# A change to a kernel

A Trainium2 kernel in raw Bass. Each change is traced through the code before it is run; then its result is given, and at the end why.

## The inputs

From the reference program:

~~~python
D_MODEL = 1024
BATCH = 1
SEQ = 1024
DEPTH = 2
DEC_BATCH = 8
DEC_SEQ = 8
PAST_LEN = 8192
PAGE_SIZE = 128
N_EVEN = (DEPTH + 1) // 2
N_ODD = DEPTH // 2
HG_HEADS = 4
HG_KDIM = 128
HG_VDIM = D_MODEL // 2 // HG_HEADS
HG_QDIM = HG_HEADS * HG_KDIM
HG_WIDTH = HG_HEADS * HG_VDIM
MLA_HEADS = 4
QK_NOPE = 128
QK_ROPE = 64
V_HEAD = 128
Q_LORA = 384
KV_LORA = 256
LAT_DIM = KV_LORA + QK_ROPE
MLA_WIDTH = MLA_HEADS * V_HEAD
MLA_SCALE = (QK_NOPE + QK_ROPE) ** -0.5
ROPE_THETA = 10000.0
Q_BLOCK = 128
NEG_BIG = -1e30
TINY = 1e-30
GLA_HEADS = 4
GLA_KEY = D_MODEL // 2
GLA_VAL = D_MODEL
GLA_HK = GLA_KEY // GLA_HEADS
GLA_HV = GLA_VAL // GLA_HEADS
GATE_RANK = 16
GATE_TAU = 16.0
D_FF = 4 * D_MODEL
CHUNK = 64
EPS = 1e-6
EVEN_SPLIT = [HG_QDIM, HG_QDIM, HG_WIDTH, HG_WIDTH, Q_LORA, KV_LORA, QK_ROPE]
EVEN_COLS = sum(EVEN_SPLIT)
ODD_SPLIT = [GLA_KEY, GLA_KEY, GLA_VAL, GLA_VAL, GATE_RANK]
ODD_COLS = sum(ODD_SPLIT)
kernel_name = 'hybrid_hgrn2_mla_gla_decode_step'
~~~

The reference program's inputs, by name, type and shape:

~~~text
x_prompt: float32 [1, 1024, 1024]
x_sample: float32 [8, 8, 1024]
cache_mla: float32 [1, 640, 128, 320]
state_hgrn: float32 [1, 8, 4, 128, 128]
state_gla: float32 [1, 8, 4, 128, 256]
page_table: int32 [8, 64]
norm_mix: float32 [2, 1024]
norm_mlp: float32 [2, 1024]
norm_final: float32 [1024]
w_in_even: float32 [1, 1024, 2752]
lower_bounds: float32 [1, 512]
hgrn_norm: float32 [1, 128]
q_norm: float32 [1, 384]
w_uq: float32 [1, 384, 768]
kv_norm: float32 [1, 256]
w_uk: float32 [1, 4, 256, 128]
w_uv: float32 [1, 4, 256, 128]
w_out_even: float32 [1, 1024, 1024]
w_in_odd: float32 [1, 1024, 3088]
w_alpha2: float32 [1, 16, 512]
b_alpha: float32 [1, 512]
gla_norm: float32 [1, 256]
w_out_odd: float32 [1, 1024, 1024]
w_up: float32 [2, 1024, 4096]
w_down: float32 [2, 4096, 1024]
~~~

## The kernel

This version passes the check below. Parts that the changes do not touch are left out, as marked.

~~~python
import math
from contextlib import ExitStack
import numpy as np
import concourse.bass as bass
from concourse import mybir
F32 = mybir.dt.float32
F32R = mybir.dt.float32r
I32 = mybir.dt.int32
ACT = mybir.ActivationFunctionType
ALU = mybir.AluOpType
AX = mybir.AxisListType
P = 128
D = 1024
KD = D // P
SEQ = 1024
NB, TS = 8, 8
NS = NB * TS
T = SEQ + NS
HEADS = 4
# ... lines 20 to 24 left out
Q_LORA, KV_LORA, ROPE = 384, 256, 64
LAT = KV_LORA + ROPE
PAGES = 64
# ... lines 28 to 33 left out
LEVELS = [1, 2, 4, 8, 16, 32, 64]
Z_Q, Z_F, Z_I, Z_G, Z_CQ, Z_CKV, Z_KR = 0, 512, 1024, 1536, 2048, 2432, 2688
# ... lines 36 to 49 left out
    def sb(self, name, shape, dt=F32):
        return self.stack.enter_context(self.nc.sbuf_tensor(f"{self.name}_{name}", shape, dt))
# ... lines 52 to 55 left out
    def ps(self, name, shape, dt=F32):
        return self.stack.enter_context(self.nc.psum_tensor(f"{self.name}_{name}", shape, dt))
    def sem(self, name):
        self.sems.append(self.nc.alloc_semaphore(f"{self.name}_{name}"))
        return self.sems[-1]
# ... lines 61 to 196 left out
    def __init__(self, s, K, sq, own=None):
        self.K, self.sq, self.own = K, sq, own
# ... lines 199 to 229 left out
        self.K, self.sq = K, sq
# ... lines 231 to 283 left out
    for step in range(KD + LAG):
# ... lines 285 to 303 left out
def mlp_stage(nc, K, name, norm, w_up, w_down, following):
    PAIRS, HALF = FF // (2 * P), T // 2
    C = HALF // 2
    N = len(PRODUCTS)
    at = {p: n for n, p in enumerate(PRODUCTS)}
    BLOCKS, GROUPS = PAIRS // 2, KD // 2
    UNITS = BLOCKS * GROUPS
# ... lines 311 to 317 left out
    STEPS_UP = len(UP)
    DOWN = [(v, p) for v in range(UNITS) for p in PRODUCTS]
    STEPS = STEPS_UP + len(DOWN)
# ... lines 321 to 327 left out
    with Stage(nc, name) as s:
# ... lines 329 to 331 left out
        sums = s.sb("sums", [P, 2, 4 * P])
# ... lines 333 to 388 left out
        def slot(i):
            if i < STEPS_UP:
                return slot_of_cut(cut(i))
            k = (i - STEPS_UP) % SLOTS_DOWN
            return [w[:, k // 2, (k % 2) * 2 * P:(k % 2 + 1) * 2 * P].rearrange("p (k n) -> p k n", n=P) for w in (w_hi, w_lo)]
# ... lines 394 to 426 left out
        FIRST_FORMS = {1: (0, 0), 2: (1, 0), 3: (1, 1), B12: (0, 1)}
# ... lines 428 to 687 left out
        def _(dve):
# ... lines 689 to 692 left out
            def x_low(p):
                n = place[p]
                for kt in range(4):
                    dve.wait_ge(xhi_done, 4 * HIGHS.index(p) + kt + 1)
                    if p in FIRST_FORMS:
                        odd, half = FIRST_FORMS[p]
# ... lines 699 to 714 left out
            def form(p, kt):
# ... lines 716 to 842 left out
        def _(pe):
# ... lines 844 to 917 left out
            for v, p in DOWN:
# ... lines 919 to 921 left out
                of, q = {1: (v - 2, 4), 2: (v - 1, 2), 6: (v, 1), 5: (v - 1, 3), 7: (v, 6), 3: (v, 5), 4: (v, 7)}[p]
# ... lines 923 to 937 left out
def even_stage(nc, K, M, following):
    GROUPS = [("q", i) for i in range(HEADS)] + [("cq", i) for i in range(3)] + [("ckv", i) for i in range(2)] + [("kr", 0)]
# ... lines 940 to 942 left out
    at = {name: g for g, name in enumerate(GROUPS)}
# ... lines 944 to 949 left out
    with Stage(nc, "even") as s:
# ... lines 951 to 953 left out
        bank = [[s.ps(f"bank{i}{c}", [P, 512]) for c in range(NC)] for i in range(2)]
# ... lines 955 to 960 left out
        sums = [K.xT[:, 6, :], K.xT[:, 7, :]]
# ... lines 962 to 967 left out
        M.z_stored = [16 * len(STORED[i::2]) for i in range(2)]
# ... lines 969 to 974 left out
        LATENTS = dict(q=(0, 3, Q_LORA, norm_q), kv=(3, 2, KV_LORA, norm_kv))
# ... lines 976 to 1014 left out
        def _(act):
# ... lines 1016 to 1024 left out
            def squares(n, name):
                slot, count, _, _ = LATENTS[name]
# ... lines 1027 to 1066 left out
        def _(dve):
# ... lines 1068 to 1099 left out
            def normalise(n, name):
                slot, count, _, weight = LATENTS[name]
# ... lines 1102 to 1162 left out
def latent_stage(nc, K, M):
# ... lines 1164 to 1177 left out
    at = {name: n for n, (name, _) in enumerate(USES)}
# ... lines 1179 to 1183 left out
    with Stage(nc, "latent") as s:
# ... lines 1185 to 1191 left out
        filled, read_act, read_dve = s.sem("filled"), s.sem("read_act"), s.sem("read_dve")
# ... lines 1193 to 1196 left out
        hq, logf, hk, sig = (K.xT[:, i, :] for i in (M.HQ, M.LOGF, M.HK, M.SIG))
        block = s.block()
        x_rot = [M.qpe[:, 0, :], M.qpe[:, 1, :], M.kpe]
        def bank_of(name):
            return ring[at[name] % RB]
# ... lines 1202 to 1223 left out
        def _(pe):
# ... lines 1225 to 1247 left out
            for n in range(8):
                h, side = n // 2, n % 2
# ... lines 1250 to 1382 left out
def prompt_attention_stage(nc, K, M):
# ... lines 1384 to 1391 left out
    with Stage(nc, "pattn") as s:
# ... lines 1393 to 1397 left out
        S = [s.ps(f"S{i}", [P, SEQ]) for i in range(2)]
# ... lines 1399 to 1401 left out
        scored, masked, topped, ntopped = s.sem("scored"), s.sem("masked"), s.sem("topped"), s.sem("ntopped")
# ... lines 1403 to 1406 left out
        pages, unit = s.sb("pages", [P, NB * PAGES], I32), s.sb("unit", [P, 1])
        table_in, index_made, starts_in, q_silu, clamped = (s.sem(n) for n in (
# ... lines 1409 to 1423 left out
        def _(pool):
            parts = M.index.shape[1] * P // pages.shape[1] // 8
            pool.wait_ge(table_in, 32)
            for n in range(parts):
                of = slice(32 * n, 32 * n + 32)
# ... lines 1429 to 1434 left out
            hq = K.xT[:, M.HQ, :]
# ... lines 1436 to 1441 left out
        def _(dve):
# ... lines 1443 to 1465 left out
            def running_sum():
                logf = K.xT[:, M.LOGF, :]
# ... lines 1468 to 1514 left out
        def _(pe):
            def score(n):
# ... lines 1517 to 1526 left out
                for c, (k0, kn) in enumerate(chunks):
                    side = own if not wide(n) else c
                    of = slice(ROPE * side, ROPE * side + ROPE)
# ... lines 1530 to 1534 left out
                last.then_inc(scored, 1)
# ... lines 1536 to 1564 left out
            keep_running(pe, K, S[0], 5)
def even_mix_stage(nc, K, M):
    Q = HEADS * TS
    GR, BL = 4, 4
    STEPS = NB * PAGES // (GR * BL)
    PER = STEPS // NB
# ... lines 1571 to 1578 stand in the diff
    C = SEQ // P
    L, LS, UC = len(LEVELS) + 1, 4, 4
    SLOTS = 2 * STEPS // HEADS
    LEAD = 4
# ... lines 1583 to 1585 left out
    def banks_in_order():
        uses = [(("k", 0, u), "D" if u in DVE_UNITS else "A") for u in range(UNITS)]
# ... lines 1588 to 1602 left out
        for step in range(STEPS):
# ... lines 1604 to 1611 left out
    at = {name: n for n, (name, _) in enumerate(USES)}
# ... lines 1613 to 1616 left out
            copies[reader] += 1
            copied_at[name] = copies[reader]
    def sigmoids_at(step):
# ... lines 1620 to 1626 stand in the diff
        p, pT = s.sb("p", [P, 512]), s.sb("pT", [P, BL, P])
        gm, nm, alpha, gsum = (s.sb(n, [P, STEPS]) for n in ("gm", "nm", "alpha", "gsum"))
        nm_new = s.sb("nm_new", [Q, NB])
        newmask = p[0:Q, :].rearrange("q (b t) -> q b t", b=NB)
        sn = pT[0:Q, :, :].rearrange("q n t -> q (n t)").rearrange("q (b t) -> q b t", b=NB)
        hq, logf, hk, hb, soft, q_dec = (K.xT[:, i, :] for i in (M.HQ, M.LOGF, M.HK, M.HB, 4, 5))
        x = [K.xT[:, 6, :], K.xT[:, 7, :]]
        gate_sig, ho = x
        dec = s.sb("dec", [P, 2, T])
        sq, rstd = dec[:, 0, :], dec[:, 1, :]
        vg = s.sb("vg", [P, T])
        k_tok, v_tok = s.sb("k_tok", [P, C + 1, P]), s.sb("v_tok", [P, C + 1, P])
        a = s.sb("a", [P, C + 1, P])
        state, s0 = s.sb("state", [P, C, P]), s.sb("s0", [P, NB, P])
        v_own = s.sb("v_own", [NS, NB, P])
        levels, starts, own = s.sb("levels", [P, L, P], I32), s.sb("starts", [P, T]), s.sb("own", [NS, NB])
        last_dec = s.sb("last_dec", [P, C + NB])
        w_norm, lb = s.sb("w_norm", [P, 1]), M.lb
        KB = [s.ps(f"KB{i}", [P, 512]) for i in range(KT)]
# ... lines 1646 to 1652 stand in the diff
        scored, gm_made, topped, expd, rescaled = (s.sem(n) for n in ("scored", "gm_made", "topped", "expd", "rescaled"))
        valued, gathered = s.sem("valued"), s.sem("gathered")
        sn_made, sn_masked, sn_topped, nm_made, pn_made = (s.sem(n) for n in (
            "sn_made", "sn_masked", "sn_topped", "nm_made", "pn_made"))
        h_const, h_norm, f_in, q_in, v_in, gate_in, s0_in = (s.sem(n) for n in (
            "h_const", "h_norm", "f_in", "q_in", "v_in", "gate_in", "s0_in"))
        ho_stored, s0_stored, state_stored, row_back = (s.sem(n) for n in ("ho_stored", "s0_stored", "state_stored", "row_back"))
# ... lines 1660 to 1662 left out
        q_silu, q_ready, logged, clamped, b_made, k_diff, expb_out, k_decay = (s.sem(n) for n in (
            "q_silu", "q_ready", "logged", "clamped", "b_made", "k_diff", "expb_out", "k_decay"))
        q_dec_made, k_dec_made, diffed, decayed, x_made, paired, a_out = (s.sem(n) for n in (
            "q_dec_made", "k_dec_made", "diffed", "decayed", "x_made", "paired", "a_out"))
        s_made, h_valued, h_o_out, rstd_out, own_made, us_out = (s.sem(n) for n in (
            "s_made", "h_valued", "h_o_out", "rstd_out", "own_made", "us_out"))
        gate_made, normed, final, last_made = (s.sem(n) for n in ("gate_made", "normed", "final", "last_made"))
        s.take_over(M.o_stored)
        block = s.block()
        def row(base, h):
            return slice(base + h * P, base + (h + 1) * P)
        def half(ap, m, second):
            n = ap.shape[-1]
# ... lines 1676 to 1679 left out
        def ring_slot(i):
            return M.lat[:, i, :] if i < M.AHEAD else lat[:, i - M.AHEAD, :]
        def latents(step, j):
# ... lines 1683 to 1688 stand in the diff
            kind, h, n = name if len(name) == 3 else (*name, 0)
            if kind == "U":
                return s_made, C * h + UC * n + UC
            if kind == "S":
                return us_out, 2 * h + n + 1
# ... lines 1694 to 1734 stand in the diff
            sp.wait_ge(diffed, 7 * HEADS)
            sp.wait_ge(ho_stored, 16 * (HEADS - 1))
            for h in range(HEADS - 1):
                sp.dma_start(K.xT[:, h, :], K.mix[row(0, h), :]).then_inc(row_back, 16)
            for h, free in enumerate((None, None, (h_valued, 2 * HEADS), (gate_made, HEADS))):
                if free is not None:
                    sp.wait_ge(*free)
                sp.dma_start(K.xT[:, 3 + h, 0:SEQ], K.mix[row(4 * P, h), 0:SEQ]).then_inc(row_back, 16)
            store_s0(HEADS - 1)
            sp.wait_ge(state_stored, 16 * HEADS)
            sp.wait_ge(s0_stored, 16 * HEADS)
            sp.wait_ge(row_back, 16 * (2 * HEADS - 1))
        @block.gpsimd
        def _(pool):
            with nc.allow_non_contiguous_dma(reason="norm weights, once"):
                pool.dma_start(w_norm[:], K.hgrn_norm[0].rearrange("(c p) -> p c", p=P)).then_inc(h_norm, 16)
            def fetch(step):
                for j in range(GR):
                    g = step * GR + j
                    pool.indirect_dma_start(ring_slot(g % RING), None, cached_rows(K),
                                            bass.IndirectOffsetOnAxis(ap=index[:, g:g + 1], axis=0)).then_inc(lat_in[g % RING], 16)
            def prepare_q(h):
                pool.wait_ge(q_sig, h)
                pool.tensor_tensor(hq, hq, soft, ALU.mult).then_inc(q_silu, 1)
                pool.wait_ge(q_silu, h)
                pool.tensor_scalar(hq, hq, P ** -0.5, None, ALU.mult).then_inc(q_ready, 1)
            def difference(h, n):
                if n == 0:
                    if h:
                        pool.wait_ge(b_made, h)
                        pool.wait_ge(*filled(("m", h - 1, NC - 1)))
                if n == 1 and h:
                    pool.wait_ge(normed, h)
                if n >= 2:
                    pool.wait_ge(x_made, 7 * h + n - 1)
# ... lines 1770 to 1774 left out
            def own_values(h):
                pool.wait_ge(*emptied(("v", h, 2)))
                if h:
                    pool.wait_ge(*filled(("S", h - 1, 1)))
                pool.tensor_tensor(v_own[:], v_tok[0:NS, C:C + 1, :].broadcast_to([NS, NB, P]),
                                   own[:].unsqueeze(2).broadcast_to([NS, NB, P]), ALU.mult).then_inc(own_made, 1)
            def gate_silu(h):
                pool.wait_ge(gate_sigged, h + 1)
                pool.tensor_tensor(vg[:], vg[:], gate_sig, ALU.mult).then_inc(gate_made, 1)
            def slot(n):
                for h in range(HEADS):
                    own_slot = n + LEAD - SLOTS * h
                    if own_slot == -1 and h:
                        prepare_q(h)
                    if 4 <= own_slot <= 10:
                        difference(h, own_slot - 4)
                    if own_slot == 11:
                        own_values(h)
                    if own_slot == 14:
                        gate_silu(h)
# ... lines 1795 to 1802 left out
            for step in range(STEPS):
                slot(2 * step)
                if step and step + 2 < STEPS:
                    pool.wait_ge(valued, step)
                    fetch(step + 2)
                slot(2 * step + 1)
        @block.tensor
        def _(pe):
            def bank(name):
                if at[name] >= KT:
                    pe.wait_ge(*emptied(USES[at[name] - KT][0]))
# ... lines 1814 to 1841 stand in the diff
                pe.wait_ge(expd, step + 1)
                for n in range(BL):
                    end = pe.transpose(b[:, n * P:(n + 1) * P], p[:, n * P:(n + 1) * P], K.ident[:])
# ... lines 1845 to 1850 stand in the diff
                    if 2 * (step + 1) == SLOTS * h + 16 - LEAD:
                        pe.wait_ge(h_o_out, h + 1)
                    if h and 2 * (step + 1) == SLOTS * h + 4 - LEAD:
                        pe.wait_ge(a_out, L * h + 1)
                for r in range(BL):
                    for j in range(GR):
                        end = pe.matmul(O[j * Q:(j + 1) * Q, 0:KV_LORA], pT[:, place[r], j * Q:(j + 1) * Q],
                                        latents(step, j)[:, r * LAT:r * LAT + KV_LORA], start=(r == 0), stop=(r == BL - 1))
# ... lines 1859 to 1867 left out
            def level(h, li):
# ... lines 1869 to 1874 left out
                else:
                    pe.wait_ge(x_made, 7 * h + li)
                    pe.wait_ge(a_out, L * h + li)
# ... lines 1878 to 1886 left out
                end.then_inc(paired, 1)
# ... lines 1888 to 1924 left out
            def slot(n):
                for h in range(HEADS):
                    own_slot = n + LEAD - SLOTS * h
                    if own_slot == first_level_at(h):
                        level(h, 0)
                    if 7 <= own_slot <= 13:
                        level(h, own_slot - 6)
                    if own_slot == VALUES_AT:
                        pe.wait_ge(v_in, 16 * h + 16)
                        turn_tokens(h, "v", vg)
                    if own_slot == 9:
                        pe.wait_ge(k_dec_made, h + 1)
                        turn_tokens(h, "d", soft)
                    if own_slot == 11:
                        chunk_states(h, 0)
                    if own_slot == 13:
                        chunk_states(h, 1)
                    if own_slot == 15:
                        head_values(h)
                    if own_slot == 17:
                        head_end(h)
            for b in range(NB):
                for c, w in ((0, P), (1, P), (2, ROPE)):
                    k = M.ckv_new[:, c, :] if c < 2 else M.kpe_new[0:ROPE, :]
                    end = pe.matmul(S[0:Q, b * NS:(b + 1) * NS], M.qs[0:w, c, b, :, :].rearrange("p h t -> p (h t)"), k,
                                    start=(c == 0), stop=(c == 2))
            end.then_inc(sn_made, 1)
            for u in range(UNITS):
                turn_keys(0, u)
            pe.wait_ge(q_made, 9)
            pe.wait_ge(sn_masked, 1)
            for step in range(STEPS):
                later = step + 1 < STEPS
                score(step)
                slot(2 * step)
# ... lines 1960 to 1966 left out
                if later:
                    for u in range(2, UNITS):
                        turn_keys(step + 1, u)
                slot(2 * step + 1)
            turn_p(STEPS - 1)
            value(STEPS - 1)
        @block.scalar
        def _(act):
            def copy_keys(step, u):
# ... lines 1976 to 1982 stand in the diff
                    act.wait_ge(*filled(("p", step - 1)))
                sums = den if step % PER == 0 else gsum
                act.activation(p[:], S[:], ACT.Exp, bias=nm[:, step:step + 1], scale=SCALE,
# ... lines 1986 to 1989 left out
            def copy_p(step):
                act.wait_ge(*filled(("p", step)))
# ... lines 1992 to 1995 left out
                act.activation(pT[:].rearrange("p n q -> p (n q)"), bank_of(("p", step))[:], ACT.Copy).then_inc(read_act, 1)
            def sigmoids(h):
                if h:
                    act.wait_ge(f_in, 16 * h)
                if h:
                    act.wait_ge(x_made, 7 * h)
                    act.wait_ge(k_dec_made, h)
                    act.wait_ge(paired, L * (h - 1) + 1)
                    act.wait_ge(*filled(("d", h - 1, 2)))
                act.activation(hk, logf, ACT.Sigmoid, scale=-1.0).then_inc(k_sig, 1)
                if h:
                    act.wait_ge(q_in, 16 * h)
                act.activation(soft, hq, ACT.Sigmoid).then_inc(q_sig, 1)
                act.wait_ge(k_sig, h)
                act.activation(logf, logf, ACT.Sigmoid).then_inc(f_sig, 1)
            def gate_sigmoid(h):
                act.wait_ge(gate_in, 16 * h + 16)
                act.wait_ge(paired, L * h + L)
                act.activation(gate_sig, vg[:], ACT.Sigmoid).then_inc(gate_sigged, 1)
            def log_gate(h):
                act.wait_ge(f_clamped, h)
                act.activation(logf, logf, ACT.Ln).then_inc(logged, 1)
            def decay_forms(h):
                if h:
                    act.wait_ge(b_made, h)
# ... lines 2021 to 2064 left out
            def slot(n):
                for h in range(HEADS):
                    own_slot = n + LEAD - SLOTS * h
                    if own_slot == 16:
                        head_out(h)
                    if own_slot == 14:
                        gate_sigmoid(h)
                    if own_slot == 1 and h:
                        log_gate(h)
                    if own_slot == 4:
                        decay_forms(h)
                    if own_slot == 5:
                        key_decay(h)
                    if own_slot == VALUES_AT:
                        copy_values(h)
                    if own_slot == 9:
                        copy_decayed_keys(h)
                    if 5 <= own_slot <= 11:
                        decays(h, own_slot - 5)
                for h in range(HEADS):
                    own_slot = n + LEAD - SLOTS * h
                    if own_slot == 17:
                        mean_logs(h)
                    if own_slot == 18:
                        root(h)
            def shift(form, to, chunk, frm):
                act.activation(q[to:to + ROPE, form, :, :],
                               M.qs[frm:frm + ROPE, chunk, :, :, :].rearrange("p b h t -> p b (h t)"), ACT.Copy).then_inc(q_made, 1)
            def after_copies(n):
                for h in range(1, HEADS):
                    if n + LEAD - SLOTS * h == -2:
                        sigmoids(h)
            shift(2, 0, 2, 0)
            shift(3, ROPE, 0, 0)
            shift(4, 0, 0, ROPE)
            shift(4, ROPE, 1, 0)
            shift(5, 0, 1, ROPE)
            shift(5, ROPE, 2, ROPE)
            for u in ACT_UNITS:
                copy_keys(0, u)
            for n in range(-2 - LEAD, -LEAD):
                slot(n)
            for b in range(NB):
                act.wait_ge(nm_made, 1)
                act.activation(pn[:, b, :], sn[:, b, :], ACT.Exp, bias=nm_new[:, b:b + 1], scale=SCALE,
                               accum_out=den_new[:, b:b + 1]).then_inc(pn_made, 1)
            for n in range(-LEAD, 0):
                slot(n)
            for step in range(STEPS):
                later = step + 1 < STEPS
# ... lines 2115 to 2125 left out
                if later:
                    for u in ACT_UNITS[1 + len(early):]:
                        copy_keys(step + 1, u)
                slot(2 * step + 1)
            copy_p(STEPS - 1)
        @block.vector
        def _(dve):
            def copy_keys(step, u):
# ... lines 2134 to 2140 stand in the diff
                out = m if step % PER == 0 else gm
                dve.tensor_reduce(out[:, col], S[:], AX.X, ALU.max).then_inc(gm_made, 1)
                dve.wait_ge(gm_made, step + 1)
                if step % PER == 0:
                    dve.tensor_scalar(nm[:, col], m[:, col], -SCALE, None, ALU.mult).then_inc(topped, 1)
                else:
                    dve.tensor_tensor(m[:, col], m[:, before], gm[:, col], ALU.max)
                    dve.tensor_scalar(nm[:, col], gm[:, col], m[:, before], -SCALE, ALU.max, ALU.mult).then_inc(topped, 1)
            def gather(step):
                col, before = slice(step, step + 1), slice(step - 1, step)
# ... lines 2151 to 2161 left out
            def mix_gate(h):
                dve.wait_ge(f_sig, h)
                dve.tensor_scalar(logf, logf, lb[:, 4, h:h + 1], lb[:, 3, h:h + 1], ALU.mult, ALU.add).then_inc(f_mixed, 1)
                dve.wait_ge(f_mixed, h)
                dve.tensor_scalar(logf, logf, TINY, None, ALU.max).then_inc(f_clamped, 1)
                dve.wait_ge(k_sig, h)
                dve.tensor_scalar(hk, hk, lb[:, 4, h:h + 1], None, ALU.mult).then_inc(k_ready, 1)
            def running_sum(h, between):
                dve.wait_ge(logged, h)
                dve.tensor_scalar(logf, logf, 0.0, None, ALU.min).then_inc(clamped, 1)
# ... lines 2172 to 2175 left out
                dve.tensor_tensor_scan(hb, starts[:], logf, 0.0, ALU.mult, ALU.add).then_inc(b_made, 1)
# ... lines 2177 to 2263 left out
            def apply_gate(h):
                dve.wait_ge(gate_made, h + 1)
                dve.wait_ge(normed, h + 1)
                dve.tensor_tensor(ho, ho, vg[:], ALU.mult).then_inc(final, 1)
            def has_running_sum(n):
                return any(n + LEAD - SLOTS * h == 3 for h in range(1, HEADS))
            def slot(n, last_keys=None):
                for h in range(HEADS):
                    own_slot = n + LEAD - SLOTS * h
                    if own_slot == -1 and h:
                        mix_gate(h)
                    if own_slot == 3 and h:
                        running_sum(h, last_keys)
                    if own_slot == 4:
                        to_chunk_end(h)
                    if own_slot == 5:
                        decayed_queries(h)
                    if own_slot == 6:
                        decayed_keys(h)
                    if own_slot == (4 if h else 7):
                        keep(h, 0)
                    if 8 <= own_slot <= 14:
                        keep(h, own_slot - 7)
                    if 6 <= own_slot <= 12:
                        scale(h, own_slot - 6)
                    if own_slot == 18:
                        normalise(h)
                for h in range(HEADS):
                    if n + LEAD - SLOTS * h == 19:
                        apply_gate(h)
            def bank_slot(n):
                for h in range(HEADS):
                    own_slot = n + LEAD - SLOTS * h
                    if own_slot == 11:
                        states(h, 0)
                    if own_slot == 13:
                        states(h, 1)
                    if own_slot == 17:
                        sample_states(h)
            dve.memset(q[ROPE:P, 2, :, :], 0.0).then_inc(q_made, 1)
            dve.memset(q[0:ROPE, 3, :, :], 0.0).then_inc(q_made, 1)
            dve.tensor_copy(q[:, 0:2, :, :], M.qs[:, 0:2, :, :, :].rearrange("p c b h t -> p c b (h t)")).then_inc(q_made, 1)
            dve.tensor_tensor(fold[:], K.ident[:, 0:Q], K.ident[:, Q:2 * Q], ALU.add).then_inc(fold_made, 1)
            for n in (2, 3):
                dve.wait_ge(fold_made, n - 1)
                dve.tensor_tensor(fold[:], fold[:], K.ident[:, n * Q:(n + 1) * Q], ALU.add).then_inc(fold_made, 1)
            for u in DVE_UNITS:
                copy_keys(0, u)
            dve.wait_ge(mask_in, 16)
            dve.wait_ge(sn_made, 1)
            dve.tensor_tensor(sn, S[0:Q, :].rearrange("p (b t) -> p b t", b=NB), newmask, ALU.add).then_inc(sn_masked, 1)
# ... lines 2315 to 2340 left out
def odd_stage(nc, K, G, following):
    GROUPS = [("R", 0), ("R", 1), ("A", 0), ("R", 2), ("R", 3), ("R", 4)]
# ... lines 2343 to 2347 left out
    at = {name: g for g, name in enumerate(GROUPS)}
# ... lines 2349 to 2352 left out
    FORMS = len(LEVELS) + 2
    K_DEC, Q_DEC = len(LEVELS), len(LEVELS) + 1
    LS = 4
# ... lines 2356 to 2373 left out
    with Stage(nc, "odd") as s:
# ... lines 2375 to 2377 left out
        bank = [[s.ps(f"bank{i}{c}", [P, 512]) for c in range(NC)] for i in range(2)]
# ... lines 2379 to 2394 left out
        gate_in, starts_in, logit_made, biased = (s.sem(n) for n in ("gate_in", "starts_in", "logit_made", "biased"))
        abs_out, sig_out, soft_out, log_sig, clamped, b_made = (s.sem(n) for n in (
# ... lines 2397 to 2407 left out
        def form(h, n):
# ... lines 2409 to 2522 left out
        def _(dve):
# ... lines 2524 to 2564 left out
            def scale(h, n):
# ... lines 2566 to 2572 left out
                if n == Q_DEC:
                    C = SEQ // P
# ... lines 2575 to 2671 left out
def gla_stage(nc, K, G):
    VC = 2
    V = VC * P
    C = SEQ // P
    L, LS = len(LEVELS) + 1, 4
    ITEMS, FB, RB = L + 1, G.FB, 5
    K_DEC, Q_DEC = len(LEVELS), len(LEVELS) + 1
    UC = 512 // V
    SLOTS = L
# ... lines 2681 to 2711 left out
    at = {name: n for n, (name, _) in enumerate(USES)}
# ... lines 2713 to 2717 left out
    with Stage(nc, "gla") as s:
# ... lines 2719 to 2724 left out
        state, s0 = s.sb("state", [P, C, V]), s.sb("s0", [P, 2, NB, V])
# ... lines 2726 to 2728 left out
        HB, PB = s.ps("HB", [P, C, P]), s.ps("PB", [P, 512])
        ring = [s.ps(f"R{i}", [P, 512]) for i in range(RB)]
        pair = [PB[0:NS, 0:NS], PB[0:NS, NS:2 * NS]]
        f_in = [s.sem(f"f_in{i}") for i in range(FB)]
        norm_in, cleared, own4_made = s.sem("norm_in"), s.sem("cleared"), s.sem("own4_made")
        k_in, v_in, q_in, gate_in, s0_in = (s.sem(n) for n in ("k_in", "v_in", "q_in", "gate_in", "s0_in"))
        filled, read_act, read_dve = s.sem("filled"), s.sem("read_act"), s.sem("read_dve")
        paired, a_out, s_made, o_read, o_summed, own_made, us_made = (s.sem(n) for n in (
            "paired", "a_out", "s_made", "o_read", "o_summed", "own_made", "us_made"))
        rstd_out, gate_made, normed, final = (s.sem(n) for n in ("rstd_out", "gate_made", "normed", "final"))
        state_stored = s.sem("state_stored")
        s0_stored, last_gate_in = [s.sem(f"s0_stored{i}") for i in range(2)], s.sem("last_gate_in")
# ... lines 2741 to 2745 left out
        def bank_of(name):
            return ring[at[name] % RB]
# ... lines 2748 to 2824 left out
        def _(pool):
# ... lines 2826 to 2845 left out
            def store_state(h):
                pool.wait_ge(s_made, C * h + C)
                pool.dma_start(K.gla_prompt[h, :, :], state[:, C - 1, :]).then_inc(state_stored, 16)
            def store_s0(h):
                pool.wait_ge(us_made, 4 * h + 4)
                pool.dma_start(K.gla_sample[:, h, :, :].rearrange("b k v -> k b v"), s0[:, h % 2, :, :]).then_inc(s0_stored[h % 2], 16)
# ... lines 2852 to 2866 left out
        def _(pe):
# ... lines 2868 to 2915 left out
            def values(h, part):
                vc, side = part // 2, part % 2
# ... lines 2918 to 2920 left out
                for n in range(4):
                    c = 4 * side + n
                    out, of = b[:, n * P:(n + 1) * P], slice(vc * P, (vc + 1) * P)
# ... lines 2924 to 2928 left out
            def sample_values(h):
# ... lines 2930 to 2933 left out
                for vc in range(VC):
                    out, of = b[:, vc * NS:(vc + 1) * NS], slice(vc * P, (vc + 1) * P)
# ... lines 2936 to 2973 left out
        def _(act):
            def value_out(h, part):
                vc, side = part // 2, part % 2
# ... lines 2977 to 3129 left out
def even_out_stage(nc, K, M, following):
    N, GR = KD, 4
    Q = HEADS * TS
# ... lines 3133 to 3146 left out
        bank = [[s.ps(f"bank{i}{c}", [P, 512]) for c in range(NC)] for i in range(2)]
# ... lines 3148 to 3359 left out
def odd_out_stage(nc, K, G, following):
    N, VC, LAST = KD, 2, 6
    V = VC * P
    with Stage(nc, "oddout") as s:
# ... lines 3364 to 3366 left out
        bank = [[s.ps(f"bank{i}{c}", [P, 512]) for c in range(NC)] for i in range(2)]
# ... lines 3368 to 3373 left out
        o_summed, mean_made, logged, rstd_out, normed, final = (s.sem(n) for n in (
# ... lines 3375 to 3517 left out
        M = Kit()
        def keep(on, name, shape, dt=F32):
            return on.enter_context(nc.sbuf_tensor(f"mla_{name}", shape, dt))
        M.wuv, M.rows_new = keep(stack, "wuv", [P, 2, HEADS, P]), keep(stack, "rows_new", [NS, LAT])
        M.ckv_new, M.kpe_new = keep(stack, "ckv_new", [P, 2, NS]), keep(stack, "kpe_new", [P, NS])
        M.qs = keep(stack, "qs", [P, 3, NB, HEADS, TS])
        M.AHEAD = 4
        M.HQ, M.LOGF, M.HK, M.HB, M.SIG = 0, 1, 2, 3, 6
        M.lb = keep(stack, "lb", [P, 5, HEADS])
        M.lat, M.index = keep(stack, "lat", [P, M.AHEAD, 4 * LAT]), keep(stack, "index", [P, NB * PAGES // 4], I32)
# ... lines 3528 to 3538 left out
        Q, M.PER = HEADS * TS, PAGES // 16
        M.fold, M.acc = keep(stack, "fold", [P, Q]), keep(stack, "acc", [P, NB, KV_LORA])
        M.m, M.den = keep(stack, "m", [P, NB * M.PER]), keep(stack, "den", [P, NB * M.PER])
        M.pn, M.m_new, M.den_new = keep(stack, "pn", [Q, NB, NS]), keep(stack, "m_new", [Q, NB]), keep(stack, "den_new", [Q, NB])
        even_mix_stage(nc, K, M)
        even_out_stage(nc, K, M, following)
def second_mixer(nc, K, between, following):
    with ExitStack() as stack:
        G = Kit()
        def keep(name, shape, dt=F32):
# ... lines 3549 to 3552 left out
        L = len(LEVELS) + 1
# ... lines 3554 to 3561 left out
        def keep(name, shape, dt=F32):
            return stack.enter_context(nc.sbuf_tensor(name, shape, dt))
        K.xT = keep("xT", [P, KD, T])
        K.ident, K.ones = keep("ident", [P, P]), keep("ones", [P, P])
        K.norms, K.eps = keep("norms", [P, 4, KD]), keep("eps", [P, 1])
        K.first, K.acc = keep("first", [P, KD * P]), keep("acc", [P, T])
# ... lines 3568 to 3577 left out
def constants():
    f = np.float32
    pos = np.concatenate([np.arange(SEQ)] + [PAGES * P + np.arange(TS)] * NB)
    inv = (ROPE_THETA ** (-np.arange(ROPE // 2) / (ROPE // 2))).astype(f)
    ang = (pos.astype(f)[None, :] * inv[:, None]).astype(np.float64)
    cos = np.tile(np.cos(ang), (4, 1)).astype(f)
    sin = np.tile(np.concatenate([-np.sin(ang), np.sin(ang)]), (2, 1)).astype(f)
    rot = np.zeros((P, P), f)
    rot[np.arange(P) ^ (ROPE // 2), np.arange(P)] = 1
    i = np.arange(P)
    s, t = i[:, None], i[None, :]
    causal = np.where(t <= s, 0, NEG).astype(f)
    tok, row = np.arange(NS), np.arange(HEADS * TS)
    seen = ((tok[None, None, :] // TS == np.arange(NB)[None, :, None])
            & (tok[None, None, :] % TS <= (row % TS)[:, None, None]))
    pairs = [s == t] + [(s // (2 * m) == t // (2 * m)) & (s % (2 * m) < m) & (t % (2 * m) >= m) for m in LEVELS]
    starts = np.ones((P, T), f)
    starts[:, 0:SEQ:P] = 0
    starts[:, SEQ::TS] = 0
    return dict(c_ident=np.eye(P, dtype=f), c_cos=cos, c_sin=sin, c_rot=rot, c_causal=causal,
# ... lines 3598 to 3603 stand in the diff
               gla_state_sample=(1, NB, HEADS, P, 2 * P))
def bind(nc, a, o):
# ... lines 3606 to 3611 stand in the diff
    K.w_up, K.w_down, K.w_uq, K.w_uk, K.w_uv = a["w_up"], a["w_down"], a["w_uq"], a["w_uk"], a["w_uv"]
    K.q_norm, K.kv_norm, K.hgrn_norm, K.gla_norm = a["q_norm"], a["kv_norm"], a["hgrn_norm"], a["gla_norm"]
    K.lower_bounds, K.w_alpha2, K.b_alpha = a["lower_bounds"], a["w_alpha2"], a["b_alpha"]
    K.c_ident, K.c_cos, K.c_sin, K.c_rot, K.c_causal = a["c_ident"], a["c_cos"], a["c_sin"], a["c_rot"], a["c_causal"]
    K.c_newmask, K.c_levels, K.c_starts, K.c_own = a["c_newmask"], a["c_levels"], a["c_starts"], a["c_own"]
    K.c_unit = a["c_unit"]
    K.z = nc.dram_tensor("projections", [Z_ROWS, T], F32, kind="Internal").ap()
    K.mix = nc.dram_tensor("mixed", [D, T], F32, kind="Internal").ap()
    K.forms = nc.dram_tensor("forms", [HEADS, len(LEVELS) + 2, P, T], F32, kind="Internal").ap()
    K.hidden = nc.dram_tensor("hidden", [len(PRODUCTS), FF // (2 * P), P, T // 2], F32, kind="Internal").ap()
    K.x_save = nc.dram_tensor("residual", [P, KD, T], F32, kind="Internal").ap()
    K.y_prompt, K.y_sample = o["y_prompt"][0], o["y_sample"].rearrange("b t d -> (b t) d")
    K.rows_prompt = o["mla_rows_prompt"][0, 0]
    K.rows_sample = o["mla_rows_sample"][0].rearrange("b t c -> (b t) c")
    K.hgrn_prompt, K.hgrn_sample = o["hgrn_state_prompt"][0, 0], o["hgrn_state_sample"][0]
    K.gla_prompt, K.gla_sample = o["gla_state_prompt"][0, 0], o["gla_state_sample"][0]
    return K
def kernel(**inputs):
# ... lines 3630 to 3636 stand in the diff
    program(nc, bind(nc, a, o))
    result = run_bass_kernel_spmd(nc, [arrays], core_ids=[0]).results[0]
    return tuple(result[f"out_{n}"] for n in OUTPUTS)
~~~

## The check

Each version is built for the chip and then run in the instruction-level simulator with its race detector on. The run must end, and the outputs must be finite and agree with the reference within bounds. A version can fail by a data race, a semaphore race, a deadlock, NaN or inf, wrong values, a read of memory that it has not written, or a refusal by the build. The simulator fills memory that was never written with NaN and refuses most reads of bytes that still belong to an earlier tile.

## Change 1, to the kernel above

~~~diff
--- before.py
+++ after.py
@@ -1571,8 +1571,10 @@
     GROUPS = STEPS * GR
     RING = 12
     KT = 4
-    UNITS = 10
-    ACT_UNITS, DVE_UNITS = (0, 2, 4, 5, 7, 8, 9), (1, 3, 6)
+    COME = (3,)
+    NCOME = len(COME)
+    UNITS = 8
+    ACT_UNITS, DVE_UNITS = (0, 2, 4, 5, 7), (1, 3, 6)
     FORMS = (0, 1, 2, 2, 3, 4)
     ROWF = BL * LAT
     place = [(n % 2) * 2 + n // 2 for n in range(BL)]
@@ -1620,7 +1622,8 @@
         return any(2 * step + LEAD - SLOTS * h == 14 for h in range(HEADS))
     with Stage(nc, "mix") as s:
         lat = s.sb("lat", [P, RING - M.AHEAD, ROWF])
-        keys = s.sb("keys", [P, UNITS, 512])
+        keys = s.sb("keys", [P, 3 * 5 * 256])
+        kd, pages = s.sb("kd", [P, 2, 4 * NCOME, LAT]), s.sb("pages", [1, NB * PAGES], I32)
         index = M.index
         q = s.sb("q", [P, 6, NB, Q])
         fold, acc, m, den, pn, m_new, den_new = M.fold, M.acc, M.m, M.den, M.pn, M.m_new, M.den_new
@@ -1646,7 +1649,8 @@
         S, O, HB = s.ps("S", [P, 512]), s.ps("O", [P, 512]), s.ps("HB", [P, C, P])
         pair = [O[0:NS, 256:256 + NS], O[0:NS, 256 + NS:256 + 2 * NS]]
         o_sample = O[:, 256 + 2 * NS:256 + 3 * NS]
-        mask_in = s.sem("mask_in")
+        mask_in, table_in = s.sem("mask_in"), s.sem("table_in")
+        kd_in = [s.sem(f"kd_in{i}") for i in range(2)]
         lat_in = [s.sem(f"lat_in{i}") for i in range(RING)]
         q_made, fold_made = s.sem("q_made"), s.sem("fold_made")
         turned, read_act, read_dve = s.sem("turned"), s.sem("read_act"), s.sem("read_dve")
@@ -1683,6 +1687,12 @@
             return ring_slot((step * GR + j) % RING)
         def bank_of(name):
             return KB[at[name] % KT]
+        def unit_width(u):
+            return 512 if u < 7 else 256
+        def wait_rows(pe, step, j):
+            g = step * GR + j
+            if g >= M.AHEAD:
+                pe.wait_ge(lat_in[g % RING], 16 * (g // RING + (g % RING >= M.AHEAD)))
         def filled(name):
             return turned, at[name] + 1
         def emptied(name):
@@ -1694,41 +1704,77 @@
             return (read_dve if kind == "k" and n in DVE_UNITS else read_act), copied_at[name]
         @block.sync
         def _(sp):
+            def fetch_keys(step):
+                if step >= 2:
+                    sp.wait_ge(scored, step - 1)
+                for n in range(NCOME):
+                    for i in range(4):
+                        c = step * 16 + 4 * COME[n] + i
+                        page = sp.value_load(pages[0:1, c:c + 1], min_val=0, max_val=K.cache_turned.shape[0] - 1)
+                        sp.dma_start(kd[:, step % 2, 4 * n + i, :],
+                                     K.cache_turned[bass.ds(page, 1), :, :].rearrange("a p c -> p (a c)")).then_inc(kd_in[step % 2], 16)
+            def store_s0(h):
+                sp.wait_ge(us_out, 2 * h + 2)
+                sp.dma_start(K.hgrn_sample[:, h, :, :].rearrange("b k v -> k b v"), s0[:]).then_inc(s0_stored, 16)
+            def store_o(h):
+                sp.wait_ge(final, h + 1)
+                sp.dma_start(K.mix[row(0, h), :], ho).then_inc(ho_stored, 16)
+            def next_state(h):
+                store_s0(h - 1)
+                sp.wait_ge(s0_stored, 16 * h)
+                sp.dma_start(s0[:], K.state_hgrn[0][:, h, :, :].rearrange("b k v -> k b v")).then_inc(s0_in, 16)
+            def next_gate(h):
+                if h:
+                    sp.wait_ge(b_made, h)
+                sp.dma_start(logf, K.z[row(Z_F, h + 1), :]).then_inc(f_in, 16)
+            def next_value(h):
+                store_o(h - 1)
+                sp.dma_start(vg[:], K.z[row(Z_I, h), :]).then_inc(v_in, 16)
+            def output_gate(h):
+                sp.wait_ge(*filled(("v", h, 2)))
+                sp.dma_start(vg[:], K.z[row(Z_G, h), :]).then_inc(gate_in, 16)
+            def next_query(h):
+                sp.wait_ge(x_made, 7 * h + 7)
+                sp.wait_ge(paired, L * h + 1)
+                sp.wait_ge(q_dec_made, h + 1)
+                sp.dma_start(hq, K.z[row(Z_Q, h + 1), :]).then_inc(q_in, 16)
+            def store_state(h):
+                sp.wait_ge(s_made, C * h + C)
+                sp.dma_start(K.hgrn_prompt[h, :, :], state[:, C - 1, :]).then_inc(state_stored, 16)
+            def slot(n):
+                for h in range(HEADS):
+                    own_slot = n + LEAD - SLOTS * h
+                    if own_slot == 1 and h:
+                        next_state(h)
+                    if own_slot == 2 and h + 1 < HEADS:
+                        next_gate(h)
+                    if own_slot == 2 and h:
+                        next_value(h)
+                    if own_slot == 5:
+                        output_gate(h)
+                    if own_slot == 12 and h + 1 < HEADS:
+                        next_query(h)
+                    if own_slot == 14:
+                        store_state(h)
+            sp.dma_start(pages[:], K.page_table).then_inc(table_in, 16)
             sp.dma_start(newmask, K.c_newmask).then_inc(mask_in, 16)
             sp.dma_start(starts[:], K.c_starts).then_inc(h_const, 16)
+            sp.wait_ge(table_in, 16)
+            fetch_keys(0)
             sp.dma_start(levels[:], K.c_levels).then_inc(h_const, 16)
             sp.dma_start(own[:], K.c_own).then_inc(h_const, 16)
             sp.dma_start(vg[:], K.z[row(Z_I, 0), :]).then_inc(v_in, 16)
             for i in range(2):
                 sp.wait_ge(M.o_stored[i], 16 * HEADS // 2)
             sp.dma_start(s0[:], K.state_hgrn[0][:, 0, :, :].rearrange("b k v -> k b v")).then_inc(s0_in, 16)
-            def store_s0(h):
-                sp.wait_ge(us_out, 2 * h + 2)
-                sp.dma_start(K.hgrn_sample[:, h, :, :].rearrange("b k v -> k b v"), s0[:]).then_inc(s0_stored, 16)
-            def store_o(h):
-                sp.wait_ge(final, h + 1)
-                sp.dma_start(K.mix[row(0, h), :], ho).then_inc(ho_stored, 16)
-            for h in range(HEADS):
-                if h:
-                    store_s0(h - 1)
-                    sp.wait_ge(s0_stored, 16 * h)
-                    sp.dma_start(s0[:], K.state_hgrn[0][:, h, :, :].rearrange("b k v -> k b v")).then_inc(s0_in, 16)
-                if h + 1 < HEADS:
-                    if h:
-                        sp.wait_ge(b_made, h)
-                    sp.dma_start(logf, K.z[row(Z_F, h + 1), :]).then_inc(f_in, 16)
-                if h:
-                    store_o(h - 1)
-                    sp.dma_start(vg[:], K.z[row(Z_I, h), :]).then_inc(v_in, 16)
-                sp.wait_ge(*filled(("v", h, 2)))
-                sp.dma_start(vg[:], K.z[row(Z_G, h), :]).then_inc(gate_in, 16)
-                if h + 1 < HEADS:
-                    sp.wait_ge(x_made, 7 * h + 7)
-                    sp.wait_ge(paired, L * h + 1)
-                    sp.wait_ge(q_dec_made, h + 1)
-                    sp.dma_start(hq, K.z[row(Z_Q, h + 1), :]).then_inc(q_in, 16)
-                sp.wait_ge(s_made, C * h + C)
-                sp.dma_start(K.hgrn_prompt[h, :, :], state[:, C - 1, :]).then_inc(state_stored, 16)
+            fetch_keys(1)
+            for n in range(-LEAD, 0):
+                slot(n)
+            for step in range(STEPS):
+                slot(2 * step)
+                if step + 2 < STEPS:
+                    fetch_keys(step + 2)
+                slot(2 * step + 1)
             sp.wait_ge(x_made, 7 * HEADS)
             sp.wait_ge(paired, L * HEADS)
             sp.wait_ge(*filled(("d", HEADS - 1, 2)))
@@ -1814,28 +1860,37 @@
                 return bank_of(name)
             def turn_keys(step, u):
                 b = bank(("k", step, u))
-                side, part_of = u // 5, u % 5
-                if part_of == 0:
-                    for j in (2 * side, 2 * side + 1):
-                        g = step * GR + j
-                        if g >= M.AHEAD:
-                            pe.wait_ge(lat_in[g % RING], 16 * (g // RING + (g % RING >= M.AHEAD)))
-                for i in range(4):
+                if u == 0:
+                    wait_rows(pe, step, 0)
+                    wait_rows(pe, step, 1)
+                if u == 5:
+                    wait_rows(pe, step, 2)
+                for i in range(unit_width(u) // P):
+                    j, part_of = (i // 2, u) if u < 5 else (2, 2 * (u - 5) + i // 2)
                     col = (i % 2) * 2 * LAT + part_of * P
-                    end = pe.transpose(b[:, i * P:(i + 1) * P], latents(step, 2 * side + i // 2)[:, col:col + P], K.ident[:])
+                    end = pe.transpose(b[:, i * P:(i + 1) * P], latents(step, j)[:, col:col + P], K.ident[:])
                 end.then_inc(turned, 1)
             def score(step):
                 b = step // PER
                 pe.wait_ge(*emptied(("k", step, ACT_UNITS[-1])))
                 pe.wait_ge(*emptied(("k", step, DVE_UNITS[-1])))
+                pe.wait_ge(kd_in[step % 2], 64 * NCOME * (step // 2 + 1))
                 if step:
                     pe.wait_ge(expd, step)
                 for f, part_of in enumerate(FORMS):
-                    odd = f // 3
+                    odd, c = f // 3, f % 3
                     for j in range(GR):
-                        end = pe.matmul(S[j * Q:(j + 1) * Q, odd * 256:(odd + 1) * 256], q[:, f, b, :],
-                                        keys[:, 5 * (j // 2) + part_of, (j % 2) * 256:(j % 2) * 256 + 256],
-                                        start=(f == 0), stop=(f == len(FORMS) - 1))
+                        out = S[j * Q:(j + 1) * Q, odd * 256:(odd + 1) * 256]
+                        if j in COME:
+                            n = COME.index(j)
+                            of = slice(0, P) if c < 2 else slice(ROPE * odd, ROPE * odd + ROPE)
+                            col = c * P + (odd * 64 if c < 2 else 0)
+                            turned_in = kd[of, step % 2, 4 * n:4 * n + 4, col:col + 64]
+                            end = pe.matmul(out.rearrange("q (r g u) -> q r g u", r=2, u=32), q[of, 5 if f == 5 else c, b, :],
+                                            turned_in.rearrange("p g (r u) -> p r g u", u=32), start=(f == 0), stop=(f == len(FORMS) - 1))
+                        else:
+                            col = part_of * 512 + j * 256 if j < 2 else 5 * 512 + part_of * 256
+                            end = pe.matmul(out, q[:, f, b, :], keys[:, col:col + 256], start=(f == 0), stop=(f == len(FORMS) - 1))
                 end.then_inc(scored, 1)
             def turn_p(step):
                 b = bank(("p", step))
@@ -1845,6 +1900,8 @@
                 end.then_inc(turned, 1)
             def value(step):
                 pe.wait_ge(*emptied(("p", step)))
+                for j in COME:
+                    wait_rows(pe, step, j)
                 if step:
                     pe.wait_ge(gathered, step)
                 for h in range(HEADS):
@@ -1976,7 +2033,8 @@
                 act.wait_ge(*filled(("k", step, u)))
                 if step:
                     act.wait_ge(scored, step)
-                act.activation(keys[:, u, :], bank_of(("k", step, u))[:], ACT.Copy).then_inc(read_act, 1)
+                w = unit_width(u)
+                act.activation(keys[:, u * 512:u * 512 + w], bank_of(("k", step, u))[:, 0:w], ACT.Copy).then_inc(read_act, 1)
             def exponentials(step):
                 act.wait_ge(topped, step + 1)
                 if step:
@@ -2134,7 +2192,8 @@
                 dve.wait_ge(*filled(("k", step, u)))
                 if step:
                     dve.wait_ge(scored, step)
-                dve.tensor_copy(keys[:, u, :], bank_of(("k", step, u))[:]).then_inc(read_dve, 1)
+                w = unit_width(u)
+                dve.tensor_copy(keys[:, u * 512:u * 512 + w], bank_of(("k", step, u))[:, 0:w]).then_inc(read_dve, 1)
             def maxima(step):
                 col, before = slice(step, step + 1), slice(step - 1, step)
                 dve.wait_ge(scored, step + 1)
@@ -3598,6 +3657,12 @@
                 c_newmask=np.where(seen, 0, NEG).astype(f), c_levels=np.stack(pairs, 1).astype(np.int32),
                 c_starts=starts, c_own=(tok[:, None] // TS == np.arange(NB)[None, :]).astype(f),
                 c_unit=(i % 32).astype(f)[:, None])
+def turned_pages(cache):
+    pages = cache[0].reshape(-1, 32, 2, 2, LAT).transpose(0, 4, 3, 2, 1).reshape(-1, LAT, P)
+    out = np.empty((pages.shape[0], P, LAT), cache.dtype)
+    out[:, :, 0:P], out[:, :, P:2 * P] = pages[:, 0:P], pages[:, P:2 * P]
+    out[:, 0:ROPE, 2 * P:], out[:, ROPE:P, 2 * P:] = pages[:, 2 * P:LAT, 0:64], pages[:, 2 * P:LAT, 64:P]
+    return out
 OUTPUTS = dict(y_prompt=(1, SEQ, D), y_sample=(NB, TS, D), mla_rows_prompt=(1, 1, SEQ, LAT),
                mla_rows_sample=(1, NB, TS, LAT), hgrn_state_prompt=(1, 1, HEADS, P, P),
                hgrn_state_sample=(1, NB, HEADS, P, P), gla_state_prompt=(1, 1, HEADS, P, 2 * P),
@@ -3606,6 +3671,7 @@
     K = Kit()
     K.x_prompt, K.x_sample = a["x_prompt"][0], a["x_sample"].rearrange("b t d -> (b t) d")
     K.cache, K.page_table = a["cache_mla"][0], a["page_table"].rearrange("(a b) p -> a (b p)", a=1)
+    K.cache_turned = a["cache_turned"]
     K.state_hgrn, K.state_gla = a["state_hgrn"], a["state_gla"]
     K.norm_mix, K.norm_mlp, K.norm_final = a["norm_mix"], a["norm_mlp"], a["norm_final"]
     K.w_in_even, K.w_out_even, K.w_in_odd, K.w_out_odd = a["w_in_even"], a["w_out_even"], a["w_in_odd"], a["w_out_odd"]
@@ -3630,7 +3696,7 @@
     import concourse.bacc as bacc
     from concourse.bass_utils import run_bass_kernel_spmd
     nc = bacc.Bacc("TRN2", target_bir_lowering=False, num_devices=1)
-    arrays = {f"in_{n}": np.ascontiguousarray(x) for n, x in {**inputs, **constants()}.items()}
+    arrays = {f"in_{n}": np.ascontiguousarray(x) for n, x in {**inputs, **constants(), "cache_turned": turned_pages(inputs["cache_mla"])}.items()}
     a = {n[3:]: nc.dram_tensor(n, x.shape, mybir.dt.from_np(x.dtype), kind="ExternalInput").ap()
          for n, x in arrays.items()}
     o = {n: nc.dram_tensor(f"out_{n}", shape, F32, kind="ExternalOutput").ap() for n, shape in OUTPUTS.items()}
~~~

### Trace

1. The hunks in order.
- Constants: `COME = (3,)`, `UNITS` 10 to 8, `ACT_UNITS` loses 8, 9.
- Buffers: `keys` flat `[P, 3840]`; new `kd [P, 2, 4, 320]`, `pages [1, 512]`.
- Semaphores: `table_in`, `kd_in[0..1]`.
- Helpers `unit_width`, `wait_rows`.
- SP: `fetch_keys` with `value_load` and a dynamic DMA; the per-head loop becomes `slot(n)`.
- PE `turn_keys`: units 5 to 7 cover group 2 only.
- PE `score`: waits on `kd_in`; group 3 reads `kd`.
- PE `value`: `wait_rows` for group 3.
- ACT and DVE `copy_keys`: flat offsets, width `w`.
- Host: `turned_pages`, `cache_turned`.

2. Numbers. STEPS = 8·64/16 = 32, PER = 4, SLOTS = 16, LEAD = 4, Q = 32, L = 8. `own_slot = n + 4 - 16h`. SBUF: `keys` shrinks from 20480 to 15360 bytes; `kd` adds 10240, `pages` 2048. Net growth is 7168 bytes per partition; the total cannot be formed from the printed lines.

3. `keys` layout. Units 0 to 4 fill 0..2559 with j = i//2. Unit 5 writes parts 0, 1 at 2560; unit 6 parts 2, 3 at 3072; unit 7 has width 256, part 4, at 3584..3839. `score` reads `5*512 + part_of*256`: 2560, 2816, 3072, 3328, 3584. All agree, and the last byte is inside 3840.

4. Rows of the ring. u = 0 waits for groups 0, 1, u = 5 for group 2, `value` for group 3. For g = 15: ring slot 3, wait 16·(1+0) = 16, the old formula. Refetch of a slot still follows `pool.wait_ge(valued, step)`. Closed.

5. `kd` reuse. `fetch_keys(s)` waits `scored >= s - 1`, so score(s−2), the last reader of buffer s%2, has finished; the increment sits on its last matmul, and the Trainium skill, TensorE: Matmul & The Clock Gate, states that matmuls finish in program order. Four DMAs add 64; score waits 64·(s//2+1): 64, 64, 128 for s = 0, 1, 2, and 1024 for s = 31. The next four on that semaphore are issued only after score(s), so the wait is the full count. Page index peaks at 31·16+12+3 = 511, after `wait_ge(table_in, 16)`. How the builder treats 128 `value_load` calls on SP is not printed.

6. Group 3 values. The host orders tokens as (bit0, bit1, u), so `col = c*P + odd*64` selects parity `odd`, and rope rows 0:64 and 64:128 hold even and odd. `q` form 5 rows 64:128 come from `shift(5, ROPE, 2, ROPE)`; form 2 rows 0:64 from `shift(2, 0, 2, 0)`. Output order (r, g, u) matches a gathered tile whose partition is page·32+u; the index build is left out. Operands stay SBUF, output PSUM.

7. Group 3 row tiles. f = 2 uses rows 0:64 and f = 5 rows 64:128, both into bank `S`, partitions 96:128. Between them stand full-row matmuls of f = 3, 4 and three of f = 5. The final j = 3 matmul writes a different quadrant from j = 0..2, but the same quadrant as j = 3 of f = 4, with only matmul order between them. A possible bank conflict, not a certain one.

8. Does the new SP order block a fetch that PE needs? `fetch_keys(k)` stands after SP slots up to 2(k−2) and before slot 2k−3. So any wait in SP slot n must be met by work that precedes PE score(k) for 2k−4 >= n. SP waits are tested:
- `output_gate` at own 5 (h = 0: n = 1) waits `filled(("v", h, 2))`, made at PE `VALUES_AT`, whose value is left out. The next fetch is k = 3, so PE slots up to n = 5 (own 9) can run.
- `next_query` at own 12 (n = 8) precedes `fetch_keys(6)`. It needs `x_made >= 7`, from DVE `scale(h, 6)` at own 12, n = 8, needing score(4) or so. PE may reach n = 11. Closed.
- `store_state` at own 14 (n = 10) precedes `fetch_keys(7)`; `s_made` comes from own 13. Closed.
- `next_state(1)` at own 1, n = 13, is own 17 of head 0. It needs `us_out >= 2`, from `sample_states` at n = 13 and PE `head_end` at n = 13, after score(6). Next fetch is k = 9; fetch 8 is already issued. Closed.

9. Own 2 for h = 1, n = 14 (step 7), which precedes `fetch_keys(9)`. `next_value(1)` waits `final >= 1`: `apply_gate(0)` at own 19, n = 15, step 7. That needs score(7), perhaps score(8), both fetched. Closed.

10. `next_gate(1)`, same slot, comes first and waits `b_made >= 1`: `running_sum(1)` at own 3, n = 15, step 7. Its chain: `logged` from ACT `log_gate(1)` at n = 13, `f_clamped` from `mix_gate(1)` at n = 11, `sigmoids(1)` after copies at n = 10. `sigmoids(1)` waits `f_in >= 16` (issued at n = −2) and `q_in >= 16` (issued at SP n = 8). All of it lies in steps 5 to 7, within fetched keys. `last_keys` copies a unit of step 8, turned by PE in step 7. No cycle shows.

11. Reverse direction: PE or others waiting on SP loads. PE waits `v_in >= 32` at `VALUES_AT` of head 1; SP issues it at n = 14 once `b_made` and `final` arrive from n = 15. The old loop issued it behind the same two waits, and DVE n = 15 needs PE work of head 0 up to n = 13 plus step 7. If `VALUES_AT` were own 2 or less the old code would have had the same cycle without `kd`. `gate_in` is wanted at own 14, issued at own 5; `s0_in` issued at own 1. `q_in` is wanted at own −2 of h+1, which is own 14 of h, issued at own 12. Closed.

12. Removed loop and its waits. The order per head is unchanged: state, gate, value, output gate, query, state store, each with its former waits. h = 0 own 2 falls at n = −2, covered by `range(-LEAD, 0)`. h = 3: own = n − 44, so own 14 is n = 58 ≤ 63; all loads are issued. Counts at the tail: `state_stored` 64, `ho_stored` 48, `s0_stored` 64 with the final `store_s0(3)`.

13. Prologue. `fetch_keys(0)` and (1) carry no `scored` wait. `fetch_keys(2)` waits `scored >= 1`; score(0) needs `q_made`, `sn_masked`, whose `mask_in` DMA is issued earlier. SP slot 0 holds own 4, empty. `h_const` still totals 48 from three DMAs.

14. Weighing. No certain race, cycle or wrong index emerged. Possible faults, in the order met: a build refusal over SP registers for 128 page loads or 7168 more bytes, then the half-row matmul in bank `S`, then a token-order mismatch. The riskiest new access is the DMA refill of `kd`, closed by `sp.wait_ge(scored, step - 1)` and `pe.wait_ge(kd_in[step % 2], ...)`. The forecast is a pass, with moderate confidence.

Verdict before the run: it passes the check (chance of passing: 57 in 100).

### Result

The version failed with a data race.

~~~text
PsumBankConflict: PSUM bank conflict (core 0): PE WRITE(mix_S) and the earlier PE WRITE(mix_S) both use PSUM bank 4, partitions 96-127, and nothing orders them: the earlier instruction is PE instruction #2383 and engine PE is only synchronized with PE instructions through #2371. PSUM collision: two Tensor Engine matmuls from different row tiles (stationary operands at SBUF partitions 0 and 64, tiling mode 64x32) write the same PSUM bank quadrant (partitions 96-127 and 96-127) without ordering. The PE array runs different row tiles of one tiling mode concurrently; on trn2 this is NRT error 1004 (PSUM_COLLISION) at 4 or more fp32 columns per matmul and silently wrong sums at 1-2 columns.
Prior Instruction I-6837 :  PE Matmult out=[dt.float32@mix_S_set+49152:[[512, 32], [1, 256]]] in=[dt.float32@mix_kd_set+256:[[2560, 64], [32, 2], [320, 4], [1, 32]], dt.float32@mix_q_set+512:[[1536, 64], [1, 32]]] start_tensor_calc=False stop_tensor_calc=False tile_size=(64, 32) tile_position=(0, 96) 
Current Instruction I-6849 :  PE Matmult out=[dt.float32@mix_S_set+49408:[[512, 32], [1, 256]]] in=[dt.float32@mix_kd_set+164096:[[2560, 64], [32, 2], [320, 4], [1, 32]], dt.float32@mix_q_set+99584:[[1536, 64], [1, 32]]] start_tensor_calc=False stop_tensor_calc=True tile_size=(64, 32) tile_position=(64, 96)  update:S[mix_scored]++1
~~~

## Trying a fix

Step 7 found it: I-6837 is f = 2, j = 3 at row tile 0, I-6849 is f = 5, j = 3 at row tile 64, both writing mix_S partitions 96-127. PE must wait for the first's completion before the second; one semaphore supplies that without moving operands.

~~~diff
--- before.py
+++ after.py
@@ -1652,4 +1652,5 @@
         mask_in, table_in = s.sem("mask_in"), s.sem("table_in")
         kd_in = [s.sem(f"kd_in{i}") for i in range(2)]
+        even_roped = s.sem("even_roped")
         lat_in = [s.sem(f"lat_in{i}") for i in range(RING)]
         q_made, fold_made = s.sem("q_made"), s.sem("fold_made")
@@ -1885,8 +1886,12 @@
                             n = COME.index(j)
                             of = slice(0, P) if c < 2 else slice(ROPE * odd, ROPE * odd + ROPE)
+                            if f == 5:
+                                pe.wait_ge(even_roped, NCOME * (step + 1))
                             col = c * P + (odd * 64 if c < 2 else 0)
                             turned_in = kd[of, step % 2, 4 * n:4 * n + 4, col:col + 64]
                             end = pe.matmul(out.rearrange("q (r g u) -> q r g u", r=2, u=32), q[of, 5 if f == 5 else c, b, :],
                                             turned_in.rearrange("p g (r u) -> p r g u", u=32), start=(f == 0), stop=(f == len(FORMS) - 1))
+                            if f == 2:
+                                end.then_inc(even_roped, 1)
                         else:
                             col = part_of * 512 + j * 256 if j < 2 else 5 * 512 + part_of * 256
~~~

The f = 2 matmul of group 3 raises even_roped once a step, and f = 5 waits for step + 1, 32 at the last step. The increment always precedes its wait on PE, so no cycle arises, and the next increment follows the wait. The scored increment stays on the last matmul. One more semaphore is needed. A hidden fault in token order, the kd refill or SP order remains possible but unlikely. Chance of passing: 86 in 100.

The patched version passed the check.

The run confirms the cause: with `even_roped` between the two half-row matmuls the check passes; the patched version was not run on a chip. It cures the fault, since PE now waits for completion of the first write. It costs one semaphore, with one increment and one wait a step. Among the printed writes to `S`, the `sn_made` loop also has a half-row operand, but only rows 0:64 and partitions 0:32, so it needs no mending.

## Why change 1 failed

The rule stands in the message and in the Trainium skill, PSUM — Partial Sum Buffer: software must synchronise different row tiles of one tiling mode that write one bank × quadrant, whatever the columns. Before the change every matmul of `score` took `q[:, f, b, :]` and all 128 rows of `keys`, so there was one row tile and queue order was enough.

A real overlap of 256 columns gives error 1004 on a chip. Whether it survives the eleven intervening matmuls was not run.

The trace in hindsight. Step 7 named the pair, then turned to j = 3 of f = 4 and ended "A possible bank conflict, not a certain one." It left open whether the full-row matmuls in between order the pair; the message shows that the check does not count them as ordering. In the failing version every `pe.wait_ge` in `score` precedes the loop, so the pair is unordered on every schedule, from score(0). The ordering cited in step 5 holds for start and end only; row tiles still run concurrently.

Step 14 was wrong that no certain race emerged. It listed this fault only as possible, after a build refusal that never came, and called the `kd` refill the riskiest access. Its token-order doubt did not materialise: the patched version keeps the same `col` and `rearrange` of `kd` in `score`, and its outputs agree with the reference. Step 3's "last byte is inside 3840" counts elements, not bytes. Step 10's "All of it lies in steps 5 to 7" does not fit the issues it names itself: `f_in` is issued at n = −2, before step 0, and `q_in` at n = 8, in step 4. Both come earlier, so its conclusion of no cycle stands. The other counts (7168 bytes, 1024, 511, 48) recount correctly.

To carry over. When a change narrows matmul operands to part of the 128 partitions, list each matmul's row start, tile size and output bank × quadrant. Two row starts of one tile size into one bank × quadrant need a wait or an explicit drain between them; different columns do not replace it, and the check does not accept other matmuls in between in its place.
